# A change to a kernel

A Trainium2 kernel in raw Bass. Each change is traced through the code before it is run; then its result is given, and at the end why.

## The inputs

From the reference program:

~~~python
D_MODEL = 1024
BATCH = 1
SEQ = 512
DEPTH = 1
D_A = D_MODEL
K_A = 3
D_B = D_MODEL
K_B = 31
N_MEM = 256
N_HEADS = 4
HEAD_DIM = D_MODEL // N_HEADS
D_ATT = N_HEADS * HEAD_DIM
N_BRANCH = 3
D_FF = 2816
K_F = 3
EPS = 1e-6
IN_SPLITS = (3 * D_A, 3 * D_A + 2 * D_B, 3 * D_A + 2 * D_B + D_ATT)
D_IN = 3 * D_A + 2 * D_B + D_ATT + N_BRANCH * D_MODEL
N_MIXERS = 4
NEG = -1e30
BIG = 1e30
T5_BUCKETS = 32
T5_MAX_DIST = 128
ATTN_HEADS = 16
HEAD_DIM_2 = D_MODEL // ATTN_HEADS
KV_HEADS = 4
GQA = ATTN_HEADS // KV_HEADS
Q_BLOCK = 128
SWA_WINDOW = 128
RWKV_HEAD = 64
RWKV_HEADS = D_MODEL // RWKV_HEAD
RWKV_LORA_W = 64
RWKV_LORA_A = 64
RWKV_GN_EPS = 64e-5
NSA_CMP_LEN = 32
NSA_CMP_STRIDE = 16
NSA_CMP_HIDDEN = 128
NSA_SEL_LEN = 64
NSA_TOPK = 16
NSA_WINDOW = 512
NSA_SEL_QCHUNK = 64
LRU_WIDTH = 1280
LRU_BLOCKS = 16
LRU_BLOCK = LRU_WIDTH // LRU_BLOCKS
LRU_C = 8.0
CONV_WIDTH = 4
_drawn_inputs = setup_inputs
def setup_inputs(seed=0):
    out = dict(first_inputs(seed))
    for name, value in second_inputs(seed + 1).items():
        if name != "x":
            out[name + "_2"] = value
    return out
def setup_inputs(seed=0):
    import zlib
    import numpy as np
    out = dict(_drawn_inputs(seed))
    spreads = {}
    factors = {'norm_mix_g': 2.859,
     'norm_mem_g': 8.0,
     'b_gate': 8.0,
     'conv_b_bias': 4.177,
     'ln_b_g': 7.733,
     'ln_b_b': 8.0,
     'norm_ffn_g': 4.333,
     'norm_final_g': 2.913,
     'norm_g_2': 5.023,
     'a_sinks_2': 33.825}
    for name, (base, spread) in spreads.items():
        noise = np.random.default_rng([zlib.crc32(name.encode()), seed]).standard_normal(out[name].shape)
        drawn = base * np.exp(spread * noise) if base else spread * noise
        out[name] = __import__('jax').numpy.asarray(drawn.astype(out[name].dtype))
    for name, factor in factors.items():
        out[name] = (out[name] * factor).astype(out[name].dtype)
    return out
~~~

## The kernel

This version passes the check below. Parts that the changes do not touch are left out, as marked.

~~~python
from contextlib import ExitStack
import concourse.bass as bass
from concourse import mybir
F32 = mybir.dt.float32
F32R = mybir.dt.float32r
ALU = mybir.AluOpType
ACT = mybir.ActivationFunctionType
AX_X = mybir.AxisListType.X
P = 128
SEQ = 512
D = 1024
KT = D // P
MEM = 256
TAPS = 31
F_TILES = 22
HEADS_A, HEADS_B, KV_B = 4, 16, 4
WINDOW = 128
EPS = 1e-6
NEG = -1e30
UNIT = KT * P
SLOTS = 4
R_KV = 0
R_LONG = 4
R_Q = 8
R_SHORT = 10
R_MIX_A = 16
R_MIX_C = 20
R_MIX_B = 24
R_OUT = 28
R_UP = 30
R_DOWN = 41
R_QKV = 47
R_Z = 50
R_LAST = 52
ROUNDS = 54
DOWN_SKIPS = 4
X_TILES = (6, 7, 9, 10, 11, 13, 14, 15)
CONV_LONG = (5, 4)
CONV_Q = 5
CONV_SHORT = (6, 0, 2, 6, 0, 4)
CONV_A = 5
CONV_ENDS = 3
LN_MEAN = 4
LN_CENTRE = {5: (0, 1), 6: (2, 3), 7: (4, 5), 8: (6, 7)}
LN_TOTAL = 9
LN_ROOT = 10
LN_TILES = {11: (0, 1), 12: (2, 3), 13: (4, 5), 14: (6, 7)}
Z_BANK = 3
PARAMS = {}
# ... lines 50 to 55 left out
N_PARAMS = _at
N_MEM, N_X, N_LN, N_FFN, N_FINAL, N_LAST = range(6)
def build(nc, weights, x, mem, params, consts, table, onehot, out):
    with ExitStack() as ctx:
        base = 16512
        top = [0]
        def sb(name, shape, dt, kb=None):
            n = 4
            for v in shape[1:]:
                n *= v
            if kb is None:
                at = TEMPS + top[0]
                top[0] += (n + 31) // 32 * 32
            else:
                at = int(kb * 1024)
            return nc.alloc_sbuf_tensor_at(name, shape, dt, offset=base + at)
        TEMPS = 185 * 1024
        def sem(name):
            return ctx.enter_context(nc.semaphore(name))
# ... lines 75 to 80 left out
        x_in = sb("x_in", [P, KT, SEQ], F32, 97)
        q = sb("q", [P, KT, SEQ], F32, 97)
        o_high = sb("o_high", [P, KT, SEQ], F32R, 97)
        mem_high = sb("mem_high", [P, KT, MEM], F32R, 113)
        mem_low = sb("mem_low", [P, KT, MEM], F32R, 121)
# ... lines 86 to 90 left out
        mem_in = sb("mem_in", [P, KT, MEM], F32, 161)
        k_mem = sb("k_mem", [P, KT, MEM], F32, 161)
        v_mem = sb("v_mem", [P, 2, D], F32, 169)
# ... lines 94 to 120 left out
        gate = sb("gate", [P, 2, SEQ], F32)
# ... lines 122 to 126 left out
        sum_sq = sb("sum_sq", [P, SEQ], F32)
        stat_col = sb("stat_col", [P, 8], F32)
        root_col = sb("root_col", [P, 8], F32)
# ... lines 130 to 135 left out
        short_t = gate[:, 1, :]
        short_y = square[:, 0, :]
        mean = conv_sum
        sum_gained = conv_sum
        ffn_y = [gate[:, 0, :], gate[:, 1, :], conv_acc, conv_sum]
        strip = part[0:HEADS_B, 0, 0:3 * P]
        neg_sb = part[0:HEADS_B, 1, 0:3 * P]
        onehot_sb = convs[0:32, 0, 0:3 * P]
        table_sb = convs[0:32, 0, 3 * P:3 * P + HEADS_B]
        rstd2 = square[:, 0, :]
        ones, ident = ones_sb[:, :], ident_sb[:, :]
        def col(name, j):
            return par[:, bass.ds(j + PARAMS[name], 1)]
        acc = ctx.enter_context(nc.psum_tensor("acc", [P, SLOTS, SEQ], F32))
        side = ctx.enter_context(nc.psum_tensor("side", [P, 4, SEQ], F32))
        strip_dram = nc.dram_tensor("strip_dram", [HEADS_B, 3 * P], F32, kind="Internal")
        rows_dram = nc.dram_tensor("rows_dram", [P, HEADS_B * 3 * P], F32, kind="Internal")
        landed = [sem(f"weights_landed{s}") for s in range(SLOTS)]
        weight_high = sem("weight_high")
        weight_low = sem("weight_low")
        unit_done = sem("unit_done")
        taken = [sem(f"result_taken{s}") for s in range(SLOTS)]
        x_landed = [sem(f"x_landed{i}") for i in range(2)]
        x_again = sem("x_again")
        mem_landed = [sem(f"mem_landed{i}") for i in range(2)]
        par_landed = sem("par_landed")
# ... lines 162 to 167 left out
        recip_done = sem("recip_done")
        root_done = sem("root_done")
        rstd_ready = sem("rstd_ready")
        scaled = sem("scaled")
        act_high = sem("act_high")
        act_low = sem("act_low")
# ... lines 174 to 210 left out
        gain2_done = sem("gain2_done")
        gained_cleared = sem("gained_cleared")
        gained_squared = sem("gained_squared")
        gained_added = sem("gained_added")
        gained_stat = sem("gained_stat")
        second_step = sem("second_step")
        root2_done = sem("root2_done")
        rstd2_ready = sem("rstd2_ready")
        rstd2_kept = sem("rstd2_kept")
        y_ready = sem("y_ready")
        sw_scores = sem("sw_scores")
        sw_step = sem("sw_step")
        sw_minus = sem("sw_minus")
        sw_sum = sem("sw_sum")
        sw_recip = sem("sw_recip")
        sw_exp = sem("sw_exp")
        sw_ready = sem("sw_ready")
        sw_turned = sem("sw_turned")
        sw_turned_act = sem("sw_turned_act")
# ... lines 230 to 235 left out
        gated_low = sem("gated_low")
        result_ready = sem("result_ready")
        stored = sem("stored")
        def uses(m, s):
            if not isinstance(m, int) or m < R_QKV:
                return m
            if m < R_LAST:
                return m - DOWN_SKIPS
            return R_Z - DOWN_SKIPS + m - R_LAST + (KT if s == Z_BANK else 0)
        def at_least(eng, s, n):
            if not isinstance(n, int) or n > 0:
                eng.wait_ge(s, n)
        def older(step):
            return sum(1 for t in range(step) if t % 8 >= 2)
        GATE_EARLY = {10: 0, 11: 1, 12: 2, 13: 3}
        def take_window(act, it):
            p, n = it // 4, it % 4
            act.wait_ge(sw_pv, it + 1)
            act.activation(o2[:, 4 * p:4 * p + 4, n * P:(n + 1) * P],
                           acc[:, 2, :].rearrange("p (r c) -> p r c", r=4), ACT.Copy).then_inc(sw_out, 1)
        block = ctx.enter_context(nc.Block())
        @block.sync
        def _(sp):
            for i in range(2):
                sp.dma_start(mem_in[:, 4 * i:4 * i + 4, :], mem[:, 4 * i:4 * i + 4, :]).then_inc(mem_landed[i], 16)
            for s in range(SLOTS):
                sp.dma_start(raw[s][:, :], weights[s]).then_inc(landed[s], 16)
            for i in range(2):
                sp.dma_start(x_in[:, 4 * i:4 * i + 4, :], x[:, 4 * i:4 * i + 4, :]).then_inc(x_landed[i], 16)
            with sp.Fori(1, ROUNDS) as m:
                for s in range(SLOTS):
# ... lines 267 to 273 left out
        def _(pool):
# ... lines 275 to 288 left out
            toeplitz = bass.AP(rows_dram, P - 1, [[row - 1, P], [3 * P, HEADS_B], [1, 2 * P]])
            pool.wait_ge(unit_done, 4 * R_QKV)
            pool.dma_start(bias[:, :, :], toeplitz).then_inc(bias_landed, 16)
            pool.wait_ge(bias_landed, 16)
        @block.scalar
        def _(act):
            def round_high(m, s):
                if isinstance(m, int) and m >= ROUNDS:
                    return
                act.wait_ge(landed[s], 16 * m + 16)
                at_least(act, unit_done, 4 * m + (s - 3))
                act.activation(w_high[:, s, :], raw[s][:, :], ACT.Copy).then_inc(weight_high, 1)
            def ahead(m, s):
                round_high(m + (s + 2) // 4, (s + 2) % 4)
            def squares(norm, k, src, width, *waits):
                n = KT * norm + k
                for w in waits:
                    act.wait_ge(*w)
                at_least(act, square_added, n - 1)
                act.activation(square[:, k % 2, 0:width], src, ACT.Square).then_inc(squared, 1)
            def root(norm, n=SEQ // P):
                act.wait_ge(recip_done, norm + 1)
                act.activation(root_col[:, 0:n], stat_col[:, 0:n], ACT.Sqrt).then_inc(root_done, 1)
            def high_tiles(first, high, width):
                for k in range(KT):
                    act.wait_ge(scaled, first + k + 1)
                    act.activation(high[:, k, :], part[:, k % 2, 0:width], ACT.Copy).then_inc(act_high, 1)
            def gate_of(m, half, bias_col=None):
                act.wait_ge(unit_done, 4 * m + (2 * half + 1))
                at_least(act, taken[2 * half + 1], m)
                act.activation(gate[:, half, :], acc[:, 2 * half, :], ACT.Sigmoid,
                               bias=0.0 if bias_col is None else bias_col).then_inc(taken[2 * half], 1)
            def x_high(k):
                act.wait_ge(scaled, KT + k + 1)
                act.activation(h_high[:, k, :], part[:, k % 2, :], ACT.Copy).then_inc(act_high, 1)
            act.dma_start(ones, consts[:, 0:P]).then_inc(par_landed, 16)
            act.dma_start(ident, consts[:, P:2 * P]).then_inc(par_landed, 16)
            act.dma_start(par[:, :], params).then_inc(par_landed, 16)
            for k in range(KT):
                squares(N_MEM, k, mem_in[:, k, :], MEM, (mem_landed[k // 4], 16))
            round_high(0, 0)
            round_high(0, 1)
            root(N_MEM, MEM // P)
            high_tiles(0, mem_high, MEM)
            for m in range(R_KV, R_LONG):
                for s in range(SLOTS):
                    ahead(m, s)
                    if m == 0:
                        for k in (2 * s, 2 * s + 1):
                            squares(N_X, k, x_in[:, k, :], SEQ, (x_landed[k // 4], 16))
                    if m < 2:
                        act.wait_ge(unit_done, 4 * m + s + 1)
                        act.activation(k_mem[:, 4 * m + s, :], acc[:, s, 0:MEM], ACT.Copy).then_inc(taken[s], 1)
                    elif s % 2 == 1:
                        act.wait_ge(unit_done, 4 * m + s + 1)
                        at = 4 * P * (m - 2) + 2 * P * (s // 2)
                        for t in range(2):
                            act.activation(v_mem[:, t, at:at + 2 * P], acc[:, s - 1 + t, 0:2 * P], ACT.Copy)\
                               .then_inc(taken[s - 1 + t], 1)
                    if m == 1 and s == 0:
                        root(N_X)
                    if 4 * m + s in X_TILES:
                        x_high(X_TILES.index(4 * m + s))
            with act.Fori(R_LONG, R_Q) as m:
                for s in range(SLOTS):
                    ahead(m, s)
                    if s % 2 == 1:
                        gate_of(m, s // 2)
            with act.Fori(R_Q, R_SHORT) as m:
                for s in range(SLOTS):
                    ahead(m, s)
                    act.wait_ge(unit_done, 4 * m + (s + 1))
                    act.activation(q[:, 4 * m + (s - 4 * R_Q), :], acc[:, s, :], ACT.Copy,
                                   scale=1.0 / 16).then_inc(taken[s], 1)
            def attend(head, stage):
                if stage == 1:
# ... lines 365 to 370 left out
                if stage == 4:
                    act.wait_ge(probs_turned, head + 1)
                    at_least(act, pv_done, head)
                    act.activation(probs_t[:, 0, :], side[:, 2, :], ACT.Copy).then_inc(turned_act, 1)
                if stage == 0 and head:
                    head -= 1
# ... lines 377 to 380 left out
            def short_body(i):
                for e in range(12):
# ... lines 383 to 385 left out
                    if what == 0:
                        act.wait_ge(unit_done, 4 * m + (s + 1))
                        at_least(act, short_step, 4 * tile - 3)
                        if tile == 0:
                            act.wait_ge(taken[1], R_SHORT)
                        act.activation(short_c, acc[:, s, :], ACT.Copy).then_inc(taken[s], 1)
                    if what == 2:
                        act.wait_ge(short_step, 4 * tile + 4)
# ... lines 394 to 397 left out
            attend(HEADS_A, 0)
            def mix_round(m, first, branch, extra=None):
                for s in range(SLOTS):
                    ahead(m, s)
                    if s % 2 == 1:
                        gate_of(m, s // 2, col("gate_b", 2 * m + (s // 2 - 2 * first + KT * branch)))
                    if extra:
                        extra(m, s)
            def merge_high(m, s):
                if s % 2 == 1:
                    j = 2 * m + (s // 2 - 2 * R_MIX_B)
                    act.wait_ge(merge_done, j + (KT + 1))
                    act.activation(m_high[:, j, :], merged[:, j, :], ACT.Copy).then_inc(merged_high, 1)
            with act.Fori(R_MIX_A, R_MIX_C) as m:
                mix_round(m, R_MIX_A, 0)
# ... lines 413 to 429 left out
            def residual_round(m, first, norm, src):
                for s in range(SLOTS):
                    ahead(m, s)
                    n = 4 * m + (s - 4 * first)
                    act.wait_ge(taken[s], uses(first, s) + 1 + (m - first))
                    at_least(act, square_added, n + (KT * norm - 1))
                    act.activation(square[:, s % 2, :], src[:, n, :], ACT.Square).then_inc(squared, 1)
# ... lines 437 to 488 left out
            def exps(step):
                lo = 0 if step % 8 >= 2 else P
                pr, sm = sw_probs[step % 3], sw_small[step % 3]
                act.wait_ge(sw_minus, step + 1)
                act.wait_ge(sw_step, 6 * step + 6)
                for r in range(4):
                    act.activation(pr[:, r, lo:], pr[:, r, lo:], ACT.Exp, bias=sm[:, 0, r:r + 1],
                                   accum_out=sm[:, 1, r:r + 1]).then_inc(sw_exp, 1)
                act.activation(sm[:, 2, :], sm[:, 2, :], ACT.Exp).then_inc(sw_exp, 1)
            def silus(tiles):
                for k in tiles:
                    act.wait_ge(taken[Z_BANK], uses(R_Z, 0) + k + 1)
                    act.activation(z[:, k, :], z[:, k, :], ACT.Silu).then_inc(z_silu, 1)
            for step in range(3):
                exps(step)
            for step in range(2 * KT):
# ... lines 505 to 507 left out
                at_least(act, sw_pv, (step - 3) // 2 + 1)
                act.activation(sw_probs_t[step % 3][:, 1, :], acc[:, 1, :], ACT.Copy).then_inc(sw_turned_act, 1)
                if step % 2 == 0 and step:
                    take_window(act, step // 2 - 1)
# ... lines 512 to 515 left out
                if step in GATE_EARLY:
                    k = GATE_EARLY[step]
                    act.wait_ge(gated, k + 1)
                    act.activation(o2_high[:, k, :], part[:, k % 2, :], ACT.Copy).then_inc(gated_high, 1)
            take_window(act, KT - 1)
            silus(range(4, KT))
            for k in range(4, KT):
                act.wait_ge(gated, k + 1)
                act.activation(o2_high[:, k, :], part[:, k % 2, :], ACT.Copy).then_inc(gated_high, 1)
            for m in range(R_LAST, ROUNDS):
                residual_round(m, R_LAST, N_LAST, x3)
            root(N_LAST)
        @block.tensor
        def _(pe):
            def product(m, s, moving, width=SEQ, blocks=range(KT), bank=None, first=True, last=True,
                        used=None, ready=None, skip=0, ends=True):
                bank = s if bank is None else bank
                pe.wait_ge(weight_low, 4 * m + (s + 1))
                if first:
                    at_least(pe, taken[bank], uses(m, bank) if used is None else used)
                for b, k in enumerate(blocks):
                    if ready:
                        pe.wait_ge(ready[0], ready[1] + k + 1)
                    for w, v in ((w_high, 0), (w_high, 1), (w_low, 0)):
                        mm = pe.matmul(acc[:, bank, 0:width], w[:, s, (skip + b) * P:(skip + b + 1) * P],
                                       moving[v][:, k, :], start=first and b == 0 and w is w_high and v == 0,
                                       stop=last and b == len(blocks) - 1 and w is w_low)
                if ends:
                    mm.then_inc(unit_done, 1)
            def two(m, s, moving, ready, width=SEQ):
                for i in range(2):
                    pe.wait_ge(weight_low, 4 * m + (s + i + 1))
                    at_least(pe, taken[s + i], uses(m, s + i))
                for k in range(KT):
                    pe.wait_ge(ready[0], ready[1] + k + 1)
                    for i in range(2):
                        for w, v in ((w_high, 0), (w_high, 1), (w_low, 0)):
                            mm = pe.matmul(acc[:, s + i, 0:width], w[:, s + i, k * P:(k + 1) * P],
                                           moving[v][:, k, :], start=k == 0 and w is w_high and v == 0,
                                           stop=k == KT - 1 and w is w_low)
                        if k == KT - 1:
                            mm.then_inc(unit_done, 1)
            def rows(m, s, still, tiles):
                pe.wait_ge(weight_low, 4 * m + (s + 2))
# ... lines 560 to 562 left out
                for t in range(tiles):
                    at = 2 * P * (t % half)
                    for k in range(KT):
                        for v, w in ((0, w_high), (0, w_low), (1, w_high)):
                            mm = pe.matmul(acc[:, s + t // half, at:at + 2 * P], still[v][:, k, t * P:(t + 1) * P],
                                           w[:, s:s + 2, k * P:(k + 1) * P], start=k == 0 and v == 0 and w is w_high,
                                           stop=k == KT - 1 and v == 1)
                mm.then_inc(unit_done, 2)
            def total(norm, width):
                pe.wait_ge(square_added, KT * (norm + 1))
                for t in range(width // P):
                    mm = pe.matmul(side[:, 3, t:t + 1], sum_sq[:, t * P:(t + 1) * P], ones[:, 0:1],
                                   start=True, stop=True)
                mm.then_inc(stat_done, 1)
            def spread(norm, width):
                pe.wait_ge(root_done, norm + 1)
                for t in range(width // P):
                    mm = pe.matmul(side[:, 3, t * P:(t + 1) * P], root_col[:, t:t + 1].broadcast_to((P, P)), ident,
                                   start=True, stop=True)
                mm.then_inc(rstd_ready, 1)
            h = (h_high, h_low)
            memory = (mem_high, mem_low)
            pe.wait_ge(par_landed, 48)
            total(N_MEM, MEM)
            spread(N_MEM, MEM)
            two(0, 0, memory, (act_low, 0), MEM)
            for s in range(2, SLOTS):
                product(0, s, memory, MEM)
            total(N_X, SEQ)
            for s in range(SLOTS):
                product(1, s, memory, MEM)
                if s == 1:
                    spread(N_X, SEQ)
            for m in range(R_KV + 2, R_LONG):
                for s in (0, 2):
                    rows(m, s, memory, 2)
            two(R_LONG, 0, h, (act_low, KT))
            for s in range(2, SLOTS):
                product(R_LONG, s, h)
            with pe.Fori(R_LONG + 1, R_SHORT) as m:
                for s in range(SLOTS):
                    product(m, s, h)
            def attend(head, stage):
                if stage == 0:
# ... lines 607 to 609 left out
                    for t in range(4):
                        for d in range(2):
                            mm = pe.matmul(side[:, t // 2, MEM * (t % 2):MEM * (t % 2) + MEM],
                                           q[:, 2 * head + d, t * P:(t + 1) * P], k_mem[:, 2 * head + d, :],
                                           start=d == 0, stop=d == 1)
                    mm.then_inc(scores_done, 1)
                if stage == 3:
                    pe.wait_ge(probs_ready, 4 * head + 4)
                    at_least(pe, turned_act, head)
                    at_least(pe, turned_dve, head)
                    for t in range(4):
                        for b in range(2):
                            mm = pe.transpose(side[:, 2 + b, t * P:(t + 1) * P], probs[:, t, b * P:(b + 1) * P],
                                              ident)
                    mm.then_inc(probs_turned, 1)
                if stage == 5:
                    pe.wait_ge(turned_act, head + 1)
                    pe.wait_ge(turned_dve, head + 1)
                    for d in range(2):
                        for b in range(2):
                            mm = pe.matmul(side[:, d, :], v_mem[:, b, (2 * head + d) * P:(2 * head + d + 1) * P],
                                           probs_t[:, b, :], start=b == 0, stop=b == 1)
                    mm.then_inc(pv_done, 1)
            for i in range(2):
                for e in range(12):
# ... lines 635 to 638 left out
            def mix_round(m, moving):
                for s in range(SLOTS):
                    product(m, s, h if s % 2 == 0 else moving)
# ... lines 642 to 644 left out
            for m in range(R_MIX_C, R_MIX_B):
                for s in range(SLOTS):
                    product(m, s, h if s % 2 == 0 else (o_high, o_low))
                    i = 4 * (m - R_MIX_C) + s
                    if i == LN_MEAN:
                        pe.wait_ge(conv_step, 32 * KT)
                        pe.matmul(side[:, 2, :], ones, conv_sum, start=True, stop=True).then_inc(mean_done, 1)
                    if i == LN_TOTAL:
                        total(N_LN, SEQ)
# ... lines 654 to 674 left out
            def down_body(i):
                for e in range(12):
                    m, s = 3 * i + (R_DOWN + e // 4), e % 4
                    blocks = (range(0, 8), range(8, 15), range(15, 22))[e % 3]
                    if e < 3:
                        pe.wait_ge(ffn_low, blocks[-1] + 1)
                    product(m, s, (f_high, f_low), blocks=blocks, bank=e // 3, first=e % 3 == 0,
                            last=e % 3 == 2, used=i + R_DOWN)
# ... lines 683 to 708 left out
            def window_of(step):
                g, n = 2 * (step // 8) + step % 2, step % 8 // 2
                return g, g // 2, 64 * (g % 2), n, (0, 1) if n else (1,)
            def scores(step):
                g, p, at, n, blocks = window_of(step)
                at_least(pe, sw_step, 6 * (step - 2) + 4)
                for r in range(4):
                    mm = pe.matmul(side[:, 2 * (step % 2) + r // 2, MEM * (r % 2) + P * blocks[0]:MEM * (r % 2) + MEM],
                                   q2[at:at + 64, 4 * p + r, n * P:(n + 1) * P],
                                   k2[at:at + 64, p, (n - 1 + blocks[0]) * P:(n + 1) * P], start=True, stop=True)
                mm.then_inc(sw_scores, 1)
            def turn(step):
                blocks = window_of(step)[4]
                pe.wait_ge(sw_ready, step + 1)
                at_least(pe, sw_turned_act, step)
                at_least(pe, sw_turned_dve, older(step))
                for b in blocks:
                    for r in range(4):
                        mm = pe.transpose(acc[:, b, r * P:(r + 1) * P], sw_probs[step % 3][:, r, b * P:(b + 1) * P],
                                          ident)
                mm.then_inc(sw_turned, 1)
            def outputs(it):
                step = 2 * it
                n, blocks = window_of(step)[3:]
                pe.wait_ge(sw_turned_act, step + 2)
                at_least(pe, sw_turned_dve, older(step + 2))
                at_least(pe, sw_out, it)
                for b in blocks:
                    for e in range(2):
                        g, _, at = window_of(step + e)[:3]
                        mm = pe.matmul(acc[at:at + 64, 2, :], v2[:, n - 1 + b, g * 64:(g + 1) * 64],
                                       sw_probs_t[(step + e) % 3][:, b, :], start=b == blocks[0], stop=b == 1)
                mm.then_inc(sw_pv, 1)
            for s in range(SLOTS):
                pe.wait_ge(taken[s], uses(R_Z, s))
# ... lines 744 to 765 left out
        def _(dve):
            def take_low(m, s):
                if isinstance(m, int) and m >= ROUNDS:
                    return
                dve.wait_ge(weight_high, 4 * m + (s + 1))
                dve.tensor_tensor(w_low[:, s, :], raw[s][:, :], w_high[:, s, :].bitcast(F32), ALU.subtract)\
                   .then_inc(weight_low, 1)
            def ahead(m, s):
                take_low(m + (s + 2) // 4, (s + 2) % 4)
            def clear_sum(n):
                dve.memset(sum_sq[:, :], 0.0).then_inc(sum_cleared, 1)
            def add_square(norm, k, slot, width=SEQ):
                n = k + KT * norm
                dve.wait_ge(squared, n + 1)
                at_least(dve, square_added, n)
                dve.wait_ge(sum_cleared, norm + 1)
                dve.tensor_tensor(sum_sq[:, 0:width], sum_sq[:, 0:width], square[:, slot, 0:width], ALU.add)\
                   .then_inc(square_added, 1)
            def mean_square(norm, width):
                n = width // P
                dve.wait_ge(stat_done, norm + 1)
                dve.tensor_scalar(stat_col[:, 0:n], side[:, 3, 0:n], 1.0 / D, EPS, ALU.mult, ALU.add)\
                   .then_inc(stat_read, 1)
                dve.wait_ge(stat_read, norm + 1)
                dve.reciprocal(stat_col[:, 0:n], stat_col[:, 0:n]).then_inc(recip_done, 1)
                clear_sum(norm + 1)
            def scale_tile(first, k, src, gain, width):
                dve.scalar_tensor_tensor(part[:, k % 2, 0:width], src, col(gain, k), side[:, 3, 0:width],
                                         ALU.mult, ALU.mult).then_inc(scaled, 1)
            def low_tile(first, k, high, low, width):
                dve.wait_ge(act_high, first + k + 1)
                dve.tensor_tensor(low[:, k, :], part[:, k % 2, 0:width], high[:, k, :].bitcast(F32), ALU.subtract)\
                   .then_inc(act_low, 1)
            def scale_all(norm, first, src, gain, high, low, width):
                dve.wait_ge(rstd_ready, norm + 1)
                for k in range(KT):
                    at_least(dve, act_low, first + k - 1)
                    scale_tile(first, k, src[:, k, :], gain, width)
                    if k:
                        low_tile(first, k - 1, high, low, width)
                low_tile(first, KT - 1, high, low, width)
            taps = list(range(1, TAPS)) + [0]
            def conv(tile, ops):
                for n in ops:
# ... lines 810 to 816 left out
                    if n == 0:
                        dve.wait_ge(taken[1 + 2 * (tile % 2)], R_LONG + tile // 2 + 1)
                        at_least(dve, conv_step, 32 * tile)
                        dve.tensor_scalar(conv_acc, long_u[:, tile, 0:SEQ], w, col("long_b", tile),
                                          ALU.mult, ALU.add).then_inc(conv_step, 1)
                    elif shift:
                        dve.wait_ge(conv_step, 32 * tile + n)
                        dve.scalar_tensor_tensor(conv_acc[:, shift:SEQ], long_u[:, tile, 1:SEQ + 1 - shift], w,
                                                 conv_acc[:, shift:SEQ], ALU.mult, ALU.add).then_inc(conv_step, 1)
                    else:
                        dve.wait_ge(conv_step, 32 * tile + n)
                        dve.scalar_tensor_tensor(long_u[:, tile, 1:SEQ + 1], long_u[:, tile, 1:SEQ + 1], w,
                                                 conv_acc, ALU.mult, ALU.add).then_inc(conv_step, 1)
            dve.memset(sum_sq[:, :], 0.0).then_inc(sum_cleared, 1)
            for k in range(KT):
                add_square(N_MEM, k, k % 2, MEM)
            dve.wait_ge(par_landed, 48)
            mean_square(N_MEM, MEM)
            take_low(0, 0)
            take_low(0, 1)
            scale_all(N_MEM, 0, mem_in, "g_mem", mem_high, mem_low, MEM)
            for m in range(R_KV, R_LONG):
                for s in range(SLOTS):
                    ahead(m, s)
                    if m == 0:
                        add_square(N_X, 2 * s, 0)
                        add_square(N_X, 2 * s + 1, 1)
                    if m == 1 and s == 0:
                        mean_square(N_X, SEQ)
                    if 4 * m + s in X_TILES:
                        k = X_TILES.index(4 * m + s)
                        dve.wait_ge(rstd_ready, N_X + 1)
                        scale_tile(KT, k, x_in[:, k, :], "g_mix", SEQ)
                        low_tile(KT, k, h_high, h_low, SEQ)
            dve.wait_ge(pads_set, 2)
            steps = TAPS + 1
            def conv_by(n, at=[0]):
                for _ in range(n):
                    conv(at[0] // steps, [at[0] % steps])
                    at[0] += 1
            for m in range(R_LONG, R_Q):
                for s in range(SLOTS):
# ... lines 859 to 861 left out
                    if s % 2 == 1:
                        half = s // 2
                        dve.wait_ge(taken[s - 1], m + 1)
                        dve.wait_ge(unit_done, 4 * m + (s + 1))
                        dve.tensor_tensor(long_u[:, 2 * (m - R_LONG) + half, 1:SEQ + 1], acc[:, s, :],
                                          gate[:, half, :], ALU.mult).then_inc(taken[s], 1)
            for m in range(R_Q, R_SHORT):
                for s in range(SLOTS):
                    ahead(m, s)
                    conv_by(CONV_Q)
            def attend(head, stage):
# ... lines 873 to 876 left out
                if stage == 2:
                    dve.wait_ge(exp_done, 4 * head + 4)
                    dve.reciprocal(small[:, 2, :], small[:, 1, :]).then_inc(recip_rows, 1)
                    dve.wait_ge(recip_rows, head + 1)
                    for t in range(4):
                        dve.tensor_scalar(probs[:, t, :], probs[:, t, :], small[:, 2, t:t + 1], None, ALU.mult)\
                           .then_inc(probs_ready, 1)
                if stage == 4:
                    dve.wait_ge(probs_turned, head + 1)
                    at_least(dve, pv_done, head)
                    dve.tensor_copy(probs_t[:, 1, :], side[:, 3, :]).then_inc(turned_dve, 1)
                if stage == 0 and head:
                    head -= 1
# ... lines 890 to 895 left out
            def short_body(i):
                for e in range(12):
# ... lines 898 to 903 left out
                    if what == 1:
                        dve.wait_ge(taken[(s - 1) % 4], m + (1 if s else 0))
                        dve.wait_ge(unit_done, 4 * m + (s + 1))
                        at_least(dve, short_step, n)
                        dve.tensor_tensor(short_t, acc[:, s, :], short_c, ALU.mult).then_inc(short_step, 1)
                        dve.wait_ge(short_step, n + 1)
                        dve.tensor_scalar(short_y, short_t, col("short_w", 3 * tile + 2), None, ALU.mult)\
                           .then_inc(short_step, 1)
                        for shift in (1, 2):
                            dve.wait_ge(short_step, n + 1 + shift)
                            ins = dve.scalar_tensor_tensor(
                                square[:, 0, shift:SEQ], gate[:, 1, 0:SEQ - shift],
                                col("short_w", 3 * tile + (2 - shift)), square[:, 0, shift:SEQ], ALU.mult, ALU.add)
                            ins.then_inc(short_step if shift == 1 else taken[s], 1)
                    if what == 2:
                        dve.wait_ge(unit_done, 4 * m + (s + 1))
# ... lines 920 to 951 left out
            def conv_part(m, s):
                conv_by(CONV_A)
# ... lines 954 to 984 left out
            def merge_low(m, s):
                if s % 2 == 1:
                    j = 2 * m + (s // 2 - 2 * R_MIX_B)
                    dve.wait_ge(merged_high, j + 1)
                    dve.tensor_tensor(m_low[:, j, :], merged[:, j, :], m_high[:, j, :].bitcast(F32), ALU.subtract)\
                       .then_inc(merged_low, 1)
# ... lines 991 to 993 left out
            def residual_round(m, first, norm, dst, src):
                for s in range(SLOTS):
                    ahead(m, s)
                    n = 4 * m + (s - 4 * first)
                    dve.wait_ge(unit_done, 4 * m + (s + 1))
                    dve.tensor_tensor(dst[:, n, :], acc[:, s, :], src[:, n, :], ALU.add).then_inc(taken[s], 1)
                    add_square(norm, n, s % 2)
# ... lines 1001 to 1055 left out
            def root_times(k):
                dve.wait_ge(unit_done, 4 * R_QKV + k + 1)
                dst, scale = (q2[:, k, :], 1.0 / 8) if k < KT else (k2[:, k - KT, :], 1.0)
                dve.scalar_tensor_tensor(dst, acc[:, k % 4, :], scale, rstd2, ALU.mult, ALU.mult)\
                   .then_inc(taken[k % 4], 1)
# ... lines 1061 to 1107 left out
            def normalised(step):
                lo = 0 if step % 8 >= 2 else P
                pr, sm = sw_probs[step % 3], sw_small[step % 3]
                dve.wait_ge(sw_exp, 5 * step + 5)
                dve.tensor_tensor(sm[:, 4, :], sm[:, 1, :], sm[:, 2, :], ALU.add).then_inc(sw_sum, 1)
                dve.wait_ge(sw_sum, step + 1)
                dve.reciprocal(sm[:, 4, :], sm[:, 4, :]).then_inc(sw_recip, 1)
                dve.wait_ge(sw_recip, step + 1)
                dve.tensor_tensor(pr[:, :, lo:], pr[:, :, lo:],
                                  sm[:, 4, :].unsqueeze(2).broadcast_to((P, 4, 2 * P - lo)), ALU.mult)\
                   .then_inc(sw_ready, 1)
            def gate_tile(k):
                dve.wait_ge(z_silu, k + 1)
                dve.wait_ge(sw_out, 4 * (k // 4) + 4)
                at_least(dve, gated_low, k - 1)
                dve.tensor_tensor(part[:, k % 2, :], o2[:, k, :], z[:, k, :], ALU.mult).then_inc(gated, 1)
            def gated_low_of(k):
                dve.wait_ge(gated_high, k + 1)
                dve.tensor_tensor(o2_low[:, k, :], part[:, k % 2, :], o2_high[:, k, :].bitcast(F32), ALU.subtract)\
                   .then_inc(gated_low, 1)
            def gate_result(j):
                dve.wait_ge(unit_done, 4 * R_Z + j + 1)
                dve.tensor_tensor(z[:, j, :], acc[:, Z_BANK, :], rstd2, ALU.mult).then_inc(taken[Z_BANK], 1)
# ... lines 1131 to 1177 left out
def kernel(**inputs):
# ... lines 1179 to 1182 left out
    def units(w):
        n = w.shape[1] // P
        return w.reshape(KT, P, n, P).transpose(2, 1, 0, 3).reshape(n, P, UNIT)
    def pairs(u, v):
        return np.stack([u, v], 1).reshape(-1, P, UNIT)
# ... lines 1188 to 1208 left out
    def channels(t):
        return np.ascontiguousarray(t.reshape(-1, KT, P).transpose(2, 1, 0))
    def cols(t):
        t = np.atleast_2d(t)
        return t.reshape(t.shape[0], -1, P).transpose(2, 1, 0).reshape(P, -1)
# ... lines 1214 to 1229 left out
    args = [nc.dram_tensor(n, v.shape, mybir.dt.from_np(v.dtype), kind="ExternalInput").ap()
            for n, v in arrays.items()]
    out = nc.dram_tensor("out", (P, KT, SEQ), F32, kind="ExternalOutput").ap()
# ... lines 1233 to 1237 left out
~~~

## The check

Each version is built for the chip and then run in the instruction-level simulator with its race detector on. The run must end, and the outputs must be finite and agree with the reference within bounds. A version can fail by a data race, a semaphore race, a deadlock, NaN or inf, wrong values, a read of memory that it has not written, or a refusal by the build. The simulator fills memory that was never written with NaN and refuses most reads of bytes that still belong to an earlier tile. The race detector takes semaphore waits and drains, with what follows from them, as order. Queue order serves between TensorE's matmuls and transposes, except in the row-tile case below; on another engine it does not order a compute instruction's write after an earlier compute instruction's read, whatever the distance. It also counts as data races, when nothing orders them, two engines on one PSUM bank and 32-partition quadrant, reads included; two matmuls from different row tiles of one tiling mode into one bank and quadrant; and two Pool instructions in which different Q7 cores both read or both write the same 16 partitions, the cores being counted from each operand's start partition. A wait on an engine's compute instruction covers its earlier compute instructions. Most reads of SBUF or PSUM bytes last written under another tensor's name are refused, padding included.

## Change 1, to the kernel above

~~~diff
--- before.py
+++ after.py
@@ -34,7 +34,9 @@
 R_LAST = 52
 ROUNDS = 54
 DOWN_SKIPS = 4
-X_TILES = (6, 7, 9, 10, 11, 13, 14, 15)
+X_TILES = (7, 8, 9, 10, 11, 12, 13, 14)
+X_SQUARES = {2: (0, 1), 3: (2, 3), 4: (4, 5), 5: (6, 7)}
+X_ROOT = 6
 CONV_LONG = (5, 4)
 CONV_Q = 5
 CONV_SHORT = (6, 0, 2, 6, 0, 4)
@@ -142,6 +144,7 @@
         neg_sb = part[0:HEADS_B, 1, 0:3 * P]
         onehot_sb = convs[0:32, 0, 0:3 * P]
         table_sb = convs[0:32, 0, 3 * P:3 * P + HEADS_B]
+        rstd_mem = gate[:, 0, 0:MEM]
         rstd2 = square[:, 0, :]
         ones, ident = ones_sb[:, :], ident_sb[:, :]
         def col(name, j):
@@ -217,6 +220,7 @@
         root2_done = sem("root2_done")
         rstd2_ready = sem("rstd2_ready")
         rstd2_kept = sem("rstd2_kept")
+        rstd_mem_kept = sem("rstd_mem_kept")
         y_ready = sem("y_ready")
         sw_scores = sem("sw_scores")
         sw_step = sem("sw_step")
@@ -242,6 +246,8 @@
             if m < R_LAST:
                 return m - DOWN_SKIPS
             return R_Z - DOWN_SKIPS + m - R_LAST + (KT if s == Z_BANK else 0)
+        def stats(norm, n):
+            return (slice(4, 4 + n), 2) if norm == N_MEM else (slice(0, n), 3)
         def at_least(eng, s, n):
             if not isinstance(n, int) or n > 0:
                 eng.wait_ge(s, n)
@@ -307,8 +313,9 @@
                 at_least(act, square_added, n - 1)
                 act.activation(square[:, k % 2, 0:width], src, ACT.Square).then_inc(squared, 1)
             def root(norm, n=SEQ // P):
+                cols, _ = stats(norm, n)
                 act.wait_ge(recip_done, norm + 1)
-                act.activation(root_col[:, 0:n], stat_col[:, 0:n], ACT.Sqrt).then_inc(root_done, 1)
+                act.activation(root_col[:, cols], stat_col[:, cols], ACT.Sqrt).then_inc(root_done, 1)
             def high_tiles(first, high, width):
                 for k in range(KT):
                     act.wait_ge(scaled, first + k + 1)
@@ -324,28 +331,30 @@
             act.dma_start(ones, consts[:, 0:P]).then_inc(par_landed, 16)
             act.dma_start(ident, consts[:, P:2 * P]).then_inc(par_landed, 16)
             act.dma_start(par[:, :], params).then_inc(par_landed, 16)
+            act.wait_ge(par_landed, 48)
             for k in range(KT):
-                squares(N_MEM, k, mem_in[:, k, :], MEM, (mem_landed[k // 4], 16))
+                act.wait_ge(mem_landed[k // 4], 16)
+                act.activation(mem_high[:, k, :], mem_in[:, k, :], ACT.Copy, scale=col("g_mem", k))\
+                   .then_inc(act_high, 1)
             round_high(0, 0)
             round_high(0, 1)
-            root(N_MEM, MEM // P)
-            high_tiles(0, mem_high, MEM)
             for m in range(R_KV, R_LONG):
                 for s in range(SLOTS):
                     ahead(m, s)
-                    if m == 0:
-                        for k in (2 * s, 2 * s + 1):
-                            squares(N_X, k, x_in[:, k, :], SEQ, (x_landed[k // 4], 16))
-                    if m < 2:
-                        act.wait_ge(unit_done, 4 * m + s + 1)
-                        act.activation(k_mem[:, 4 * m + s, :], acc[:, s, 0:MEM], ACT.Copy).then_inc(taken[s], 1)
-                    elif s % 2 == 1:
+                    if m == 0 and s == 0:
+                        for k in range(KT):
+                            squares(N_MEM, k, mem_in[:, k, :], MEM, (mem_landed[k // 4], 16))
+                    if m == 0 and s == 1:
+                        root(N_MEM, MEM // P)
+                    for k in X_SQUARES.get(4 * m + s, ()):
+                        squares(N_X, k, x_in[:, k, :], SEQ, (x_landed[k // 4], 16))
+                    if m >= 2 and s % 2 == 1:
                         act.wait_ge(unit_done, 4 * m + s + 1)
                         at = 4 * P * (m - 2) + 2 * P * (s // 2)
                         for t in range(2):
-                            act.activation(v_mem[:, t, at:at + 2 * P], acc[:, s - 1 + t, 0:2 * P], ACT.Copy)\
-                               .then_inc(taken[s - 1 + t], 1)
-                    if m == 1 and s == 0:
+                            act.activation(v_mem[:, t, at:at + 2 * P], acc[:, s - 1 + t, 0:2 * P], ACT.Copy,
+                                           scale=root_col[:, 4 + t:5 + t]).then_inc(taken[s - 1 + t], 1)
+                    if 4 * m + s == X_ROOT:
                         root(N_X)
                     if 4 * m + s in X_TILES:
                         x_high(X_TILES.index(4 * m + s))
@@ -570,28 +579,31 @@
                 mm.then_inc(unit_done, 2)
             def total(norm, width):
                 pe.wait_ge(square_added, KT * (norm + 1))
+                bank = stats(norm, 1)[1]
                 for t in range(width // P):
-                    mm = pe.matmul(side[:, 3, t:t + 1], sum_sq[:, t * P:(t + 1) * P], ones[:, 0:1],
+                    mm = pe.matmul(side[:, bank, t:t + 1], sum_sq[:, t * P:(t + 1) * P], ones[:, 0:1],
                                    start=True, stop=True)
                 mm.then_inc(stat_done, 1)
             def spread(norm, width):
                 pe.wait_ge(root_done, norm + 1)
+                cols, bank = stats(norm, width // P)
                 for t in range(width // P):
-                    mm = pe.matmul(side[:, 3, t * P:(t + 1) * P], root_col[:, t:t + 1].broadcast_to((P, P)), ident,
+                    mm = pe.matmul(side[:, bank, t * P:(t + 1) * P], root_col[:, cols][:, t:t + 1].broadcast_to((P, P)), ident,
                                    start=True, stop=True)
                 mm.then_inc(rstd_ready, 1)
             h = (h_high, h_low)
             memory = (mem_high, mem_low)
             pe.wait_ge(par_landed, 48)
-            total(N_MEM, MEM)
-            spread(N_MEM, MEM)
             two(0, 0, memory, (act_low, 0), MEM)
-            for s in range(2, SLOTS):
-                product(0, s, memory, MEM)
-            total(N_X, SEQ)
-            for s in range(SLOTS):
-                product(1, s, memory, MEM)
-                if s == 1:
+            for i in range(2, 2 * SLOTS):
+                if i == 3:
+                    total(N_MEM, MEM)
+                if i == 4:
+                    spread(N_MEM, MEM)
+                product(i // 4, i % 4, memory, MEM)
+                if i == X_ROOT - 1:
+                    total(N_X, SEQ)
+                if i == X_ROOT:
                     spread(N_X, SEQ)
             for m in range(R_KV + 2, R_LONG):
                 for s in (0, 2):
@@ -783,11 +795,12 @@
                    .then_inc(square_added, 1)
             def mean_square(norm, width):
                 n = width // P
+                cols, bank = stats(norm, n)
                 dve.wait_ge(stat_done, norm + 1)
-                dve.tensor_scalar(stat_col[:, 0:n], side[:, 3, 0:n], 1.0 / D, EPS, ALU.mult, ALU.add)\
+                dve.tensor_scalar(stat_col[:, cols], side[:, bank, 0:n], 1.0 / D, EPS, ALU.mult, ALU.add)\
                    .then_inc(stat_read, 1)
                 dve.wait_ge(stat_read, norm + 1)
-                dve.reciprocal(stat_col[:, 0:n], stat_col[:, 0:n]).then_inc(recip_done, 1)
+                dve.reciprocal(stat_col[:, cols], stat_col[:, cols]).then_inc(recip_done, 1)
                 clear_sum(norm + 1)
             def scale_tile(first, k, src, gain, width):
                 dve.scalar_tensor_tensor(part[:, k % 2, 0:width], src, col(gain, k), side[:, 3, 0:width],
@@ -828,20 +841,33 @@
                         dve.scalar_tensor_tensor(long_u[:, tile, 1:SEQ + 1], long_u[:, tile, 1:SEQ + 1], w,
                                                  conv_acc, ALU.mult, ALU.add).then_inc(conv_step, 1)
             dve.memset(sum_sq[:, :], 0.0).then_inc(sum_cleared, 1)
+            dve.wait_ge(par_landed, 48)
             for k in range(KT):
-                add_square(N_MEM, k, k % 2, MEM)
-            dve.wait_ge(par_landed, 48)
-            mean_square(N_MEM, MEM)
+                dve.wait_ge(act_high, k + 1)
+                dve.scalar_tensor_tensor(mem_low[:, k, :], mem_in[:, k, :], col("g_mem", k),
+                                         mem_high[:, k, :].bitcast(F32), ALU.mult, ALU.subtract).then_inc(act_low, 1)
             take_low(0, 0)
             take_low(0, 1)
-            scale_all(N_MEM, 0, mem_in, "g_mem", mem_high, mem_low, MEM)
             for m in range(R_KV, R_LONG):
                 for s in range(SLOTS):
                     ahead(m, s)
-                    if m == 0:
-                        add_square(N_X, 2 * s, 0)
-                        add_square(N_X, 2 * s + 1, 1)
-                    if m == 1 and s == 0:
+                    i = 4 * m + s
+                    if i == 0:
+                        for k in range(KT):
+                            add_square(N_MEM, k, k % 2, MEM)
+                    if i == 1:
+                        mean_square(N_MEM, MEM)
+                    for k in X_SQUARES.get(i, ()):
+                        add_square(N_X, k, k % 2)
+                    for k in ((0, 1, 2, 3) if i == 3 else (i,) if 3 < i < 2 * SLOTS else ()):
+                        if k == 0:
+                            dve.wait_ge(rstd_ready, N_MEM + 1)
+                            dve.tensor_copy(rstd_mem, side[:, 2, 0:MEM]).then_inc(rstd_mem_kept, 1)
+                            dve.wait_ge(rstd_mem_kept, 1)
+                        dve.wait_ge(unit_done, k + 1)
+                        dve.tensor_tensor(k_mem[:, k, :], acc[:, k % 4, 0:MEM], rstd_mem, ALU.mult)\
+                           .then_inc(taken[k % 4], 1)
+                    if i == X_ROOT:
                         mean_square(N_X, SEQ)
                     if 4 * m + s in X_TILES:
                         k = X_TILES.index(4 * m + s)
~~~

### Trace

1. The hunks, in order.
- Constants: `X_TILES` becomes (7..14); `X_SQUARES` and `X_ROOT = 6` are new.
- `rstd_mem = gate[:, 0, 0:MEM]` is a new view of the `gate` tensor.
- `rstd_mem_kept` is a new semaphore.
- `stats()` gives N_MEM columns 4.. and `side` bank 2, and every other norm columns 0.. and bank 3.
- ACT `root` uses those columns of `stat_col` and `root_col`.
- ACT prologue: waits `par_landed`, writes `mem_high = mem_in * g` with `act_high` +1 each. The N_MEM squares move to i=0, the root to i=1, the N_X squares to i=2..5. The `k_mem` copies and `high_tiles(0, mem_high, MEM)` go. `v_mem` copies gain `scale=root_col[:, 4 + t:5 + t]`.
- PE: `total` and `spread` use the bank from `stats`. N_MEM total comes before unit 3 and its spread before unit 4; N_X total follows unit 5 and its spread follows unit 6.
- DVE `mean_square` uses the new columns and bank.
- DVE prologue: `mem_low` is formed directly with `act_low` +1. `scale_all(N_MEM, ...)` goes. `rstd_mem` is copied, and `k_mem` is written by DVE with `taken` +1.

2. Memory operand path. ACT waits `par_landed` 48 and `mem_landed[k // 4]` 16, then writes `mem_high[:, k]`. DVE waits `act_high` k+1, then computes `mem_in * g - mem_high`. Both operands are in SBUF, and the column pointer is a [P,1] operand, which the Trainium skill's ScalarE page allows as a scale. `act_high` and `act_low` both end at 8. PE `two(0, 0, memory, (act_low, 0), MEM)` waits `act_low` 1..8, so the product inputs are ordered.

3. First trips, N_MEM statistics. At i=0 ACT runs `round_high(0, 2)` with no `unit_done` wait (the value is -1), then the squares. Square k waits `square_added` k-1, which DVE supplies in `add_square` at its i=0, after `take_low(0, 2)`. PE finishes units 0, 1 and 2 (`weight_low` 3), then `total` waits `square_added` 8 and writes `side[:, 2, 0:2]`. DVE at i=1 waits `stat_done` 1, writes `stat_col[4:6]`, raises `recip_done` to 1 and clears `sum_sq`. PE has already read `sum_sq`, by `stat_done`. ACT at i=1 writes `root_col[4:6]`. PE runs unit 3 (`weight_low` 4, from DVE i=1), then the spread into bank 2 after `root_done` 1. DVE's read of that bank precedes the root, so no collision arises there.

4. Does writing `k_mem` race with reads of `mem_in`? Both sit at 161 KiB. ACT's reads of `mem_in` for the squares are covered because DVE waits `rstd_ready` 1, which follows `root_done` and an ACT queue position after the squares. DVE's own reads for `mem_low` need more than queue order. The `unit_done` k+1 wait supplies it, since PE waited `act_low` 8 before unit 0 completed. Nothing reads `mem_in` later. This is ordered.

5. Is `rstd_mem` safe against the gate writes? DVE writes it at i=3, waits `rstd_mem_kept` 1, and last reads it for k=7 at i=7. The first ACT gate write, at m=4, s=1, waits `unit_done` 18. That implies `weight_low` 17, which DVE issues at i=14, after the k=7 read. A wait on an engine's compute instruction covers its earlier compute instructions, so this is ordered too.

6. PSUM slots in the second round. `product(1, 0)` waits `taken[0]` 1, supplied by DVE k=0 at i=3. DVE at i=3 waits `unit_done` 1..4, all reached before spread. At i=4 DVE k=4 waits `unit_done` 5. Unit 4 needs `weight_low` 5, from `take_low(1, 0)` at DVE i=2, which needs ACT `round_high(1, 0)` at `unit_done` 1. No cycle forms.

7. N_X statistics, middle trips. Squares 0,1 at i=2 wait `square_added` 7 and 8. Squares 6,7 come at i=5. PE `total(N_X)` after unit 5 waits `square_added` 16 and writes bank 3, distinct from bank 2. DVE i=6 runs k=6 after `unit_done` 7. PE's unit 6 needs `weight_low` 7 (DVE i=4) and `taken[2]` 1, both present. Then DVE runs `mean_square(N_X)`, ACT at i=6 runs the root, and PE spreads with `root_done` 2. `rstd_ready` becomes 2.

8. Trip i=7 and removed increments. DVE does `take_low(2, 1)`; ACT's matching rounding needs `unit_done` 6. DVE then does k=7 after `unit_done` 8, waits `rstd_ready` 2, and runs `scale_tile(KT, 0, ...)`. That instruction ends in `.then_inc(scaled, 1)`. What does `scaled` hold? In the old code `scale_all(N_MEM, ...)` made 8 increments first, so this tile gave 9. That call is gone. The replacement `mem_low` instruction increments `act_low` only. In the printed prologue and loop no other line raises `scaled`, so it becomes 1.

9. Who waits for it? ACT at i=7 calls `x_high(0)`, which no hunk touches: `act.wait_ge(scaled, KT + k + 1)`, that is 9. DVE's next instruction is in `low_tile(KT, 0, ...)`: `dve.wait_ge(act_high, first + k + 1)`, also 9. `act_high` is 8 from the memory tiles, and the ninth increment belongs to `x_high(0)` itself. ACT waits for `scaled` 9 while DVE waits for `act_high` 9 at `scaled` 1. Could later scale tiles fill the gap? All eight would bring only 8, and DVE cannot reach the second one.

10. Could an unseen increment help? Lines 275 to 288 of the Pool stream are left out. The old count, however, was exactly 8 plus one per x tile on DVE, and the diff changes nothing in Pool. The printed lines supply no missing eight.

11. Rest of the machine. PE passes `rows(2, 0)` at most, where `weight_low` 10 exists from DVE i=7. `rows(2, 2)` needs `weight_low` 12, which DVE issues at i=8 and i=9 and never reaches. The wait lines inside `rows` are partly left out but cannot release ACT or DVE.

12. The remaining change. `v_mem` takes the per-partition scale `root_col[:, 4 + t]`, written at i=1 by ACT before m=2. `root_done` 1 is waited by PE ahead of unit 4, and ACT waits `unit_done` of round 2 before the copy, so the value is ordered.

13. Weighing. Steps 2 to 7 and 12 show no race, collision or unwritten read ahead of i=7. The certain fault is the base of `scaled`: eight increments left with `scale_all`, while `x_high` still counts from KT. The expected outcome is a hang, ACT and DVE waiting on each other at x tile 0, on every schedule.

Verdict before the run: it deadlocks (chance of passing: 2 in 100).

### Result

The version deadlocked.

~~~text
DeadlockException: Deadlock detected!
simulate(): machine quiescent with 18 timeline(s) still parked — deadlock:
  core 0 I-187: parked on SemWait { wait: SyncWait { sync_type: semaphore, id: 143, ant_name: Some("ln_low"), wait_mode: sem_ge_imm, wait_value: Some(8), wait_reg: None }, receive_overhead_ns: 8 }
  core 0 I-1905: parked on SemWait { wait: SyncWait { sync_type: semaphore, id: 105, ant_name: Some("weight_low"), wait_mode: sem_ge_imm, wait_value: Some(12), wait_reg: None }, receive_overhead_ns: 12 }
  core 0 I-299: parked on SemWait { wait: SyncWait { sync_type: semaphore, id: 126, ant_name: Some("scaled"), wait_mode: sem_ge_imm, wait_value: Some(9), wait_reg: None }, receive_overhead_ns: 8 }
  core 0 I-6095: parked on SemWait { wait: SyncWait { sync_type: semaphore, id: 127, ant_name: Some("act_high"), wait_mode: sem_ge_imm, wait_value: Some(9), wait_reg: None }, receive_overhead_ns: 7 }
[cut]
~~~

## Trying a fix

Steps 8 and 9 found this: `scaled` 9 is the ACT wait in `x_high(0)`, `act_high` 9 the DVE wait in `low_tile(KT, 0, ...)`; `weight_low` 12 follows. The message is cut. The repair owes `scaled` eight counts before x tile 0, keeping every later base.

~~~diff
--- before.py
+++ after.py
@@ -221,5 +221,4 @@
         rstd2_ready = sem("rstd2_ready")
         rstd2_kept = sem("rstd2_kept")
-        rstd_mem_kept = sem("rstd_mem_kept")
         y_ready = sem("y_ready")
         sw_scores = sem("sw_scores")
@@ -863,6 +862,6 @@
                         if k == 0:
                             dve.wait_ge(rstd_ready, N_MEM + 1)
-                            dve.tensor_copy(rstd_mem, side[:, 2, 0:MEM]).then_inc(rstd_mem_kept, 1)
-                            dve.wait_ge(rstd_mem_kept, 1)
+                            dve.tensor_copy(rstd_mem, side[:, 2, 0:MEM]).then_inc(scaled, KT)
+                            dve.wait_ge(scaled, KT)
                         dve.wait_ge(unit_done, k + 1)
                         dve.tensor_tensor(k_mem[:, k, :], acc[:, k % 4, 0:MEM], rstd_mem, ALU.mult)\
~~~

The copy into `rstd_mem` raises `scaled` to 8 at i=3, and its own wait still orders the `k_mem` reads. Tile 0 then gives 9, and `x_high(0)` can release `low_tile`. Tile 1 is scaled only after that release, so its increment is no semaphore race. Later bases stay as before. The risk lies in left-out waits, perhaps in Pool, that leaned on the old early end of `mem_in`; a pass is likelier. Chance of passing: 83 in 100.

The patched version passed the check.

The run confirms that eight counts on `scaled` before x tile 0 end the hang. It cures the fault: the copy into `rstd_mem` supplies them, and its own wait still guards the `k_mem` products. Nothing of the change is given up except the separate `rstd_mem_kept`. The forecast's risk in Pool was a guess at left-out lines, and the check found no such fault; the patched version was not run on a chip.

## Why change 1 failed

The rule comes from the code: a threshold must be reachable by increments that are not behind it. Before the change, the eight `scale_tile` increments of `scale_all(N_MEM, 0, mem_in, ...)` made up the base from which `x_high` counts.

A chip would hang too; the Trainium skill's page on debugging hangs names unsatisfiable semaphore waits as a cause (not run).

The trace in hindsight. Steps 8 and 9 decided it; the message prints the two thresholds, while the values held come from counting increments in the code. Step 11's account of `rows(2, 2)` also matches.

Step 5 is false in "waits `unit_done` 18": `gate_of(4, 0)` waits `4 * m + (2 * half + 1)` = 17. Its conclusion stands, since `two(R_LONG, 0, ...)` waits `weight_low` 17 and 18 first.

Step 10 leaned partly on left-out Pool lines; the result settles that no hidden increments brought `scaled` to its threshold. The patched version's pass supports the conclusions of steps 2 to 7 and 12 for the simulator only. No second fault showed.

To carry over. When a change removes a block that incremented a cumulative semaphore, list every later wait on that semaphore and recompute its base, separately from companion counters such as `act_high` that the new code still feeds.
